# A change to a kernel

A Trainium2 kernel in Tile for eight cores. Each change is traced through the code before it is run; then its result is given, and at the end why.

## The inputs

From the reference program:

~~~python
D_MODEL = 1024
BATCH = 1
SEQ = 256
DEPTH = 2
RMS_EPS = 1e-6
ROPE_THETA = 500000.0
SSD_HEAD_DIM = 64
SSD_D_INNER = D_MODEL
SSD_HEADS = SSD_D_INNER // SSD_HEAD_DIM
SSD_GROUPS = 4
SSD_D_STATE = 128
SSD_CONV = 4
SSD_CHUNK = 256
SSD_CONV_DIM = SSD_D_INNER + 2 * SSD_GROUPS * SSD_D_STATE
DIL_PAIRS = ((128, 1), (512, 4), (2048, 16))
DIL_HEAD_DIM = 64
DIL_HEADS_PER_GROUP = 8
DIL_HEADS = DIL_HEADS_PER_GROUP * len(DIL_PAIRS)
DIL_QKV = DIL_HEADS * DIL_HEAD_DIM
DIL_OUT = DIL_HEADS_PER_GROUP * DIL_HEAD_DIM
MOBA_HEAD_DIM = 64
MOBA_WIDTH = D_MODEL
MOBA_HEADS = MOBA_WIDTH // MOBA_HEAD_DIM
MOBA_BLOCK = 256
MOBA_TOPK = 3
MOBA_Q_CHUNK = 16
EVEN_IN_SIZES = (SSD_D_INNER, SSD_CONV_DIM, SSD_HEADS, DIL_QKV, DIL_QKV, DIL_QKV, DIL_OUT)
EVEN_IN = sum(EVEN_IN_SIZES)
EVEN_MIX = SSD_D_INNER + DIL_OUT
ODD_IN = 4 * MOBA_WIDTH
N_EVEN = (DEPTH + 1) // 2
N_ODD = DEPTH // 2
kernel_name = "hybrid_ssd_dilated_moba_trunk"
~~~

The reference program's inputs, by name, type and shape, before any split over the cores:

~~~text
x: bfloat16 [1, 256, 1024]
even_norm_w: bfloat16 [1, 1024]
even_w_in: bfloat16 [1, 1024, 8208]
even_conv_w: bfloat16 [1, 2048, 4]
even_conv_b: bfloat16 [1, 2048]
even_dt_bias: bfloat16 [1, 16]
even_a_log: bfloat16 [1, 16]
even_d_skip: bfloat16 [1, 16]
even_ssd_norm_w: bfloat16 [1, 1024]
even_q_norm: bfloat16 [1, 64]
even_k_norm: bfloat16 [1, 64]
even_w_out: bfloat16 [1, 1536, 1024]
odd_norm_w: bfloat16 [1, 1024]
odd_w_in: bfloat16 [1, 1024, 4096]
odd_q_norm: bfloat16 [1, 64]
odd_k_norm: bfloat16 [1, 64]
odd_w_out: bfloat16 [1, 1024, 1024]
~~~

## The kernel

This version passes the check below.

~~~python
from contextlib import ExitStack
import ml_dtypes
import numpy as np
import concourse.bass as bass
from concourse import mybir
BF = mybir.dt.bfloat16
F32 = mybir.dt.float32
HF = mybir.dt.float16
ACT = mybir.ActivationFunctionType
ALU = mybir.AluOpType
AX = mybir.AxisListType
NEG = -1e30
EPS = 1e-6
def input_shard_spec():
    cores = ("core_a", "core_b", "hbm")
    return {
        "even_dt_bias": (None, cores),
        "even_a_log": (None, cores),
        "even_d_skip": (None, cores),
        "even_ssd_norm_w": (None, cores),
        "even_w_out": (None, None, cores),
        "odd_norm_w": (None, cores),
        "odd_w_out": (None, None, cores),
    }
def _tables():
    p = np.arange(128)[:, None]
    c = np.arange(128)[None, :]
    ident = (p == c).astype(np.float32)
    tri = (p <= c).astype(np.float32)
    ones = np.ones((128, 128), np.float32)
    strict = (p > c).astype(np.float32)
    mats = np.concatenate([ident, tri, ones, tri, strict], axis=1)
    d = p - c
    keep = [(d >= 0) & (d <= 63), (d >= 0) & (d <= 64), (d >= 1) & (d <= 64),
            (d >= 0) & (d % 2 == 0), (d >= 0) & (d % 8 == 0), d >= 0]
    masks = np.where(np.concatenate(keep, axis=1), 0.0, NEG).astype(np.float32)
    order = np.concatenate([2 * np.arange(128) + b for b in range(2)])
    inv = (500000.0 ** (-np.arange(8, dtype=np.float32) * 2.0 / 16)).astype(np.float32)
    rope = []
    for tok in (order, np.arange(256)):
        ang = tok.astype(np.float32)[:, None] * inv[None, :]
        co, si = np.cos(ang), np.sin(ang)
        cs = np.concatenate([co, co], axis=1).reshape(2, 128, 16)
        sn = np.concatenate([si, -si], axis=1).reshape(2, 128, 16)
        rope += [cs, sn]
    rope = np.stack(rope).transpose(2, 0, 1, 3).reshape(128, 128)
    return (
        mats.astype(np.float16),
        ident.astype(ml_dtypes.bfloat16),
        masks.astype(ml_dtypes.bfloat16),
        np.ascontiguousarray(rope.astype(np.float32)),
    )
def kernel(tc, ins, outs):
    nc = tc.nc
    mm = nc.tensor.matmul
    tp = nc.tensor.transpose
    V, S, G = nc.vector, nc.scalar, nc.gpsimd
    mats_np, identb_np, masks_np, rope_np = _tables()
    identb_d = nc.inline_tensor(identb_np, name="identb_tbl")
    mats_d = nc.inline_tensor(mats_np, name="mats_tbl")
    sel_np = np.zeros((8, 8), np.float32)
    for c in range(8):
        sel_np[c, c // 2 * 2:c // 2 * 2 + 2] = 1.0 / 256
    sel_d = nc.inline_tensor(sel_np, name="sel_tbl")
    masks_d = nc.inline_tensor(masks_np, name="masks_tbl")
    rope_d = nc.inline_tensor(rope_np, name="rope_tbl")
    groups = [list(range(8))]
    AG = "R p f -> S p R f"
    with ExitStack() as ctx:
        cp = ctx.enter_context(tc.sbuf_pool(name="cp", bufs=1))
        wk = ctx.enter_context(tc.sbuf_pool(name="wk", bufs=1))
        ps = ctx.enter_context(tc.tile_pool(name="ps", bufs=5, space=bass.MemoryType.PSUM))
        pacc = ctx.enter_context(tc.tile_pool(name="pacc", bufs=1, space=bass.MemoryType.PSUM))
        def bank(shape, dt=F32):
            return ps.tile(shape, dt, tag="ps", name="ps")
        ss_all = wk.tile([128, 8, 2], F32, name="ss_all")
        y_all = wk.tile([128, 8, 256], HF, name="y_all")
        o_all = wk.tile([64, 8, 256], HF, name="o_all")
        h1_all = [wk.tile([128, 8, 128], HF, name=f"h1_all{a}") for a in range(2)]
        ss1_all = wk.tile([128, 8, 2], F32, name="ss1_all")
        o1_all = [wk.tile([128, 8, 128], HF, name=f"o1_all{a}") for a in range(2)]
        fin_all = [wk.tile([128, 8, 128], BF, name=f"fin_all{a}") for a in range(2)]
        identb = cp.tile([128, 128], BF, name="identb")
        x_sb = wk.tile([128, 2, 1024], BF, name="x_sb")
        xr = ins["x"][0].rearrange("(a p) d -> p a d", p=128)
        mats = cp.tile([128, 640], HF, name="mats")
        rowA = cp.tile([1, 6], BF, name="rowA")
        rowQ = cp.tile([1, 4, 64], BF, name="rowQ")
        rowN = cp.tile([1, 2, 128], BF, name="rowN")
        cw = cp.tile([128, 3, 4], BF, name="cw")
        cb = cp.tile([1, 3, 128], BF, name="cb")
        nc.sync.dma_start(out=x_sb[:, 0, :], in_=xr[:, 0, :])
        nc.scalar.dma_start(out=identb[:], in_=identb_d[:, :])
        nc.scalar.dma_start(out=x_sb[:, 1, :], in_=xr[:, 1, :])
        S.preload_act_table_set("natural_log_exp_and_others")
        nc.scalar.dma_start(out=mats[:], in_=mats_d[:, :])
        ident = mats[:, 0:128]
        tri = mats[:, 128:256]
        T01 = mats[:, 128:384]
        ones = mats[:, 256:384]
        m01 = mats[:, 128:512]
        strict = mats[:, 512:640]
        pid = nc.sync.partition_id()
        par = pid // 2
        gpid = nc.gpsimd.partition_id()
        gpar = gpid // 2
        def load(eng, name, shape, src, dt=BF, pool=cp):
            t = pool.tile(shape, dt, name=name)
            eng.dma_start(out=t[:], in_=src)
            return t
        nw0 = load(G, "nw0", [128, 8], ins["even_norm_w"][0].rearrange("(p k) -> p k", k=8))
        cwr, cbr = ins["even_conv_w"][0], ins["even_conv_b"]
        G.dma_start(out=cw[:, 0, :], in_=cwr[bass.ds(gpid * 128, 128), :])
        G.dma_start(out=cw[:, 1:3, :], in_=cwr[1024:2048, :].rearrange("(j c) k -> c j k", j=2)[bass.ds(gpar * 128, 128), :, :])
        rope = load(G, "rope", [128, 4, 2, 16], rope_d[:, :].rearrange("p (a b c) -> p a b c", a=4, b=2), dt=F32)
        G.dma_start(out=cb[:, 0, :], in_=cbr[:, bass.ds(gpid * 128, 128)])
        G.dma_start(out=cb[:, 1:3, :], in_=cbr[:, 1024:2048].rearrange("o (j c) -> o j c", j=2)[:, :, bass.ds(gpar * 128, 128)])
        G.dma_start(out=rowN[:, 0, :], in_=ins["even_ssd_norm_w"][0:1, :])
        G.dma_start(out=rowN[:, 1, :], in_=ins["odd_norm_w"][0:1, :])
        for i, n in enumerate(("odd_q_norm", "odd_k_norm")):
            G.dma_start(out=rowQ[:, 2 + i, :], in_=ins[n][0:1, :])
        w0 = ins["even_w_in"][0]
        w0r = w0.rearrange("(p k) f -> p k f", k=8)
        w0h = w0[:, 3088:8208].rearrange("(p k) (j f) -> p k j f", k=8, f=512)
        wh = wk.tile([128, 8, 10, 64], BF, name="wh")
        wxbc = wk.tile([128, 3, 8, 128], BF, name="wxbc")
        wdt = wk.tile([128, 8, 2], BF, name="wdt")
        wz = wk.tile([128, 8, 128], BF, name="wz")
        def load_head(j):
            nc.sync.dma_start(out=wh[:, :, j, :], in_=w0h[:, :, j, bass.ds(pid * 64, 64)])
        nc.sync.dma_start(out=wdt[:], in_=w0r[:, :, bass.ds(pid * 2 + 3072, 2)])
        nc.sync.dma_start(out=wxbc[:, 0], in_=w0r[:, :, bass.ds(pid * 128 + 1024, 128)])
        nc.sync.dma_start(out=rowA[:, 0:2], in_=ins["even_dt_bias"][0:1, :])
        nc.sync.dma_start(out=rowA[:, 2:4], in_=ins["even_a_log"][0:1, :])
        nc.sync.dma_start(out=wxbc[:, 1], in_=w0r[:, :, bass.ds(par * 128 + 2048, 128)])
        nc.sync.dma_start(out=rowA[:, 4:6], in_=ins["even_d_skip"][0:1, :])
        nc.sync.dma_start(out=rowQ[:, 0, :], in_=ins["even_q_norm"][0:1, :])
        nc.sync.dma_start(out=wxbc[:, 2], in_=w0r[:, :, bass.ds(par * 128 + 2560, 128)])
        nc.sync.dma_start(out=rowQ[:, 1, :], in_=ins["even_k_norm"][0:1, :])
        for j in range(6):
            load_head(j)
        nc.sync.dma_start(out=wz[:], in_=w0r[:, :, bass.ds(pid * 128, 128)])
        masks = load(nc.sync, "masks", [128, 768], masks_d[:, :])
        sel = load(nc.sync, "sel", [128, 8], sel_d[bass.ds(pid, 1), :].broadcast_to([128, 8]), dt=F32)
        for j in (9, 6, 7, 8):
            load_head(j)
        x_own = load(nc.sync, "x_own", [128, 2, 128], xr[:, :, bass.ds(pid * 128, 128)])
        w_o0 = ins["even_w_out"][0]
        wo0 = load(nc.sync, "wo0", [128, 8, 128], w_o0[0:1024, :].rearrange("(r p) f -> p r f", p=128))
        wo0o = load(nc.sync, "wo0o", [64, 8, 128], w_o0[1024:1536, :].rearrange("(r p) f -> p r f", p=64))
        w1 = wk.tile([128, 8, 4, 128], BF, name="w1")
        w1r = ins["odd_w_in"][0].rearrange("(r p) (j f) -> p r j f", p=128, f=1024)
        wo1 = cp.tile([128, 8, 128], BF, name="wo1")
        def load_w1(j):
            nc.sync.dma_start(out=w1[:, :, j, :], in_=w1r[:, :, j, bass.ds(pid * 128, 128)])
        load_w1(0)
        cc = ctx.enter_context(
            tc.collective(
                replica_groups=groups,
                shared_outs=[ss_all[:], y_all[:], o_all[:], ss1_all[:]]
                + [t[:] for t in h1_all + o1_all + fin_all],
                sems=10,
            )
        )
        sems = list(cc.sems)
        def gather(i, dst, src, pat=AG):
            inc = cc.remote_dma_broadcast_einops(dst, src, remote_sem=sems[i], repeat=pat)
            cc.wait_inc(sems[i], inc, acquire=[dst])
        raw = wk.tile([128, 3, 259], HF, name="raw")
        qz = wk.tile([128, 2, 256], HF, name="qz")
        qz1 = wk.tile([128, 2, 256], HF, name="qz1")
        wrm = cp.tile([128, 512], BF, name="wrm")
        nhalf = cp.tile([128, 6], F32, name="nhalf")
        V.memset(wrm[:], 0.0)
        V.memset(nhalf[:], -0.5)
        V.memset(raw[:, :, 0:3], 0.0)
        V.memset(qz[:], 0.0)
        V.memset(qz1[:], 0.0)
        xaT = pacc.tile([128, 512], F32, name="xaT")
        pscs = [pacc.tile([128, 512], F32, tag=f"xa{a}", name=f"psc{a}") for a in range(2)]
        nw0f = cp.tile([128, 8], F32, name="nw0f")
        identf = cp.tile([128, 128], F32, name="identf")
        E = mybir.EngineType
        ctx.enter_context(tc.manual_schedule(engines={E.PE, E.DVE, E.Activation, E.Pool}))
        def warm(n):
            for _ in range(n):
                mm(xaT[:], wrm[:, 0:128], wrm[:], start=True, stop=True)
        ss0 = wk.tile([128, 2], F32, name="ss0")
        junk = wk.tile([128, 2, 1024], BF, name="junk")
        hT = wk.tile([128, 8, 256], HF, name="hT")
        pT = [bank([128, 4, 256], BF) for _ in range(2)]
        warm(6)
        for a in range(2):
            S.activation(junk[:, a, :], x_sb[:, a, :], ACT.Square, accum_out=ss0[:, a:a + 1])
            xv = x_sb[:, a, :].rearrange("t (p k) -> t k p", k=8)
            for k in range(8):
                tp(pT[k // 4][:, k % 4, 128 * a:128 * a + 128], xv[:, k, :], identb[:])
        V.tensor_copy(identf[:], identb[:])
        V.tensor_copy(nw0f[:], nw0[:])
        msr = wk.tile([128, 2, 2], F32, name="msr")
        ms0, r0 = msr[:, 0, :], msr[:, 1, :]
        rdiag = wk.tile([128, 2, 128], HF, name="rdiag")
        warm(6)
        def evac_h(k, eng):
            if eng is S:
                S.activation(hT[:, k, :], pT[k // 4][:, k % 4, :], ACT.Copy, scale=nw0f[:, k:k + 1])
            else:
                V.tensor_scalar(hT[:, k, :], pT[k // 4][:, k % 4, :], nw0f[:, k:k + 1], None, ALU.mult)
        evac_h(0, V)
        V.tensor_scalar(ms0, ss0[:], 1.0 / 1024, EPS, ALU.mult, ALU.add)
        S.activation(r0, ms0, ACT.Ln)
        S.activation(r0, r0, ACT.Exp, scale=-0.5)
        for k in (1, 2, 3):
            evac_h(k, V)
        for a in range(2):
            V.tensor_scalar(rdiag[:, a, :], ident, r0[:, a:a + 1], None, ALU.mult)
        for k in (5, 6, 7):
            evac_h(k, S)
        evac_h(4, V)
        hTp = hT[:].rearrange("p k (m b) -> p k b m", b=2)
        cwf = cp.tile([128, 3, 4], F32, name="cwf")
        V.tensor_copy(cwf[:], cw[:])
        diag = wk.tile([128, 3, 4, 128], HF, name="diag")
        for k in range(4):
            V.tensor_scalar(diag[:, 0, k, :], ident, cwf[:, 0, k:k + 1], None, ALU.mult)
            G.tensor_scalar(diag[:, 2, k, :], ident, cwf[:, 2, k:k + 1], None, ALU.mult)
        pdt = bank([128, 2, 2])
        for a in range(2):
            for k in range(8):
                mm(pdt[:, a, :], hT[:, k, 128 * a:128 * a + 128], wdt[:, k, :], start=k == 0, stop=k == 7)
        R0b = wk.tile([128, 256], F32, name="R0b")
        pR = bank([128, 256])
        mm(pR[:], ones, rdiag[:].rearrange("p a c -> p (a c)"), start=True, stop=True)
        S.copy(R0b[:], pR[:])
        pxs = [bank([128, 1, 256])]
        for k in range(8):
            mm(pxs[0][:, 0, :], wxbc[:, 0, k, :], hT[:, k, :], start=k == 0, stop=k == 7)
        bc = bank([128, 4])
        orow = ones[0:1, :]
        mm(bc[:, 0:4], orow, rowA[:, 0:4], start=True, stop=True)
        V.tensor_tensor(raw[:, 0, 3:259], pxs[0][:, 0, :], R0b[:], ALU.mult)
        bca = cp.tile([128, 4], F32, name="bca")
        V.tensor_copy(bca[:], bc[:])
        dtb = bca[:, 0:2]
        aneg = wk.tile([128, 2], F32, name="aneg")
        S.activation(aneg[:], bca[:, 2:4], ACT.Exp)
        dv = wk.tile([128, 2, 2], F32, name="dv")
        for a in range(2):
            V.scalar_tensor_tensor(dv[:, a, :], pdt[:, a, :], r0[:, a:a + 1], dtb, ALU.mult, ALU.add)
        dab = wk.tile([128, 4], F32, name="dab")
        dvf = dv[:].rearrange("p a h -> p (a h)")
        V.scalar_tensor_tensor(dab[:], dvf, -1.0, dvf, ALU.mult, ALU.max)
        S.activation(dab[:], dab[:], ACT.Exp, scale=-1.0)
        S.activation(dab[:], dab[:], ACT.Ln, bias=1.0)
        S.preload_act_table_set("exp_and_others")
        for k in range(4):
            V.tensor_scalar(diag[:, 1, k, :], ident, cwf[:, 1, k:k + 1], None, ALU.mult)
        dts = wk.tile([128, 2, 2], F32, name="dts")
        dtsf = dts[:].rearrange("p a h -> p (a h)")
        V.scalar_tensor_tensor(dtsf, dvf, 0.0, dab[:], ALU.max, ALU.add)
        av = wk.tile([128, 2, 2], F32, name="av")
        V.scalar_tensor_tensor(av[:], dts[:], -1.0, aneg[:].unsqueeze(1).broadcast_to([128, 2, 2]), ALU.mult, ALU.mult)
        av16 = wk.tile([128, 2, 2], HF, name="av16")
        G.tensor_copy(av16[:], av[:])
        dth = wk.tile([128, 2, 2], F32, name="dth")
        G.tensor_scalar(dth[:].rearrange("p a h -> p (a h)"), dtsf, 0.125, None, ALU.mult)
        pxs.append(bank([128, 2, 256]))
        for k in range(8):
            mm(pxs[1][:, 0, :], wxbc[:, 1, k, :], hT[:, k, :], start=k == 0, stop=k == 7)
        for k in range(8):
            mm(pxs[1][:, 1, :], wxbc[:, 2, k, :], hT[:, k, :], start=k == 0, stop=k == 7)
        act = wk.tile([128, 3, 256], HF, name="act")
        thc = wk.tile([128, 3, 256], F32, name="thc")
        onesr = mats[0:1, 256:384].unsqueeze(1).broadcast_to([1, 2, 128])
        def conv_mm(pc, j, jj):
            for k in range(4):
                mm(pc[:, jj, :], diag[:, j, k, :], raw[:, j, k:k + 256], start=k == 0, stop=False)
            mm(pc[:, jj, :], cb[0:1, j, :], onesr, start=False, stop=True)
        V.tensor_tensor(raw[:, 1, 3:259], pxs[1][:, 0, :], R0b[:], ALU.mult)
        V.tensor_tensor(raw[:, 2, 3:259], pxs[1][:, 1, :], R0b[:], ALU.mult)
        Ls = []
        for h in range(2):
            L = wk.tile([128, 2, 128], HF, name=f"L{h}")
            V.tensor_scalar(L[:, 0, :], strict, av[:, 0, h:h + 1], None, ALU.mult)
            V.tensor_scalar(L[:, 1, :], strict, av[:, 1, h:h + 1], None, ALU.mult)
            Ls.append(L)
        pcx = bank([128, 1, 256])
        conv_mm(pcx, 0, 0)
        S.activation(thc[:, 0:1, :], pcx[:], ACT.Tanh, scale=0.5)
        Es = []
        for h in range(2):
            L = Ls[h]
            pd = bank([128, 384])
            mm(pd[:, 0:256], L[:, 0, :], T01, start=True, stop=False)
            mm(pd[:, 128:256], av16[:, 1, h:h + 1].broadcast_to([128, 128]), tri, start=False, stop=False)
            mm(pd[:, 256:384], L[:, 1, :], tri, start=False, stop=True)
            e = wk.tile([128, 384], HF, name=f"E{h}")
            S.activation(e[:], pd[:], ACT.Exp)
            Es.append(e)
        def rope_tables(l, nh, rows):
            cwt = cp.tile([128, 2, 2, nh, 16], F32, name=f"cwt{l}")
            swt = cp.tile([128, 2, 2, nh, 16], F32, name=f"swt{l}")
            w32 = cp.tile([128, 2, 16], F32, name=f"w32{l}")
            G.tensor_scalar(w32[:, 0, :], rows[:, 0:16], 0.125, None, ALU.mult)
            G.tensor_copy(w32[:, 1, :], rows[:, 64:80])
            for u in range(2):
                for v in range(2):
                    n, b = (u, v) if l == 0 else (v, u)
                    for i, t in enumerate((cwt, swt)):
                        G.tensor_tensor(t[:, u, v],
                                        rope[:, 2 * l + i, b, :].unsqueeze(1).broadcast_to([128, nh, 16]),
                                        w32[:, n, :].unsqueeze(1).broadcast_to([128, nh, 16]), ALU.mult)
            return cwt, swt
        def col_weight(l, rows):
            wq = cp.tile([128, 1], F32, name=f"wq{l}")
            n = rows.shape[1]
            V.scalar_tensor_tensor(wq[:], rows[:, n - 2:n - 1], 0.125, rows[:, n - 1:n], ALU.mult, ALU.mult)
            V.memset(wq[0:16, :], 1.0)
            V.memset(wq[64:80, :], 1.0)
            return wq
        class Norm:
            def __init__(self, name, src, tables, wide=0):
                self.src = src
                self.n = n = src.shape[1]
                self.w = n + wide
                self.cwt, self.swt = [t.rearrange("p a h e -> p (a h) e") for t in tables]
                self.sq = wk.tile([128, n, 64], F32, name=f"sq{name}")
                self.ssq = wk.tile([128, self.w], F32, name=f"ssq{name}")
                self.rs = wk.tile([128, self.w], F32, name=f"rs{name}")
                self.ra = wk.tile([128, n, 16], F32, name=f"ra{name}")
                self.rb = wk.tile([128, n, 16], F32, name=f"rb{name}")
                self.rc = wk.tile([128, n, 16], F32, name=f"rc{name}")
                self.out = wk.tile([128, n, 64], HF, name=f"qn{name}")
            def square(self):
                S.activation(self.sq[:], self.src, ACT.Square)
            def turn(self):
                V.tensor_tensor(self.ra[:], self.src[:, :, 0:16], self.cwt, ALU.mult)
                V.tensor_tensor(self.rb[:], self.src[:, :, 0:16], self.swt, ALU.mult)
            def total(self):
                V.tensor_reduce(self.ssq[:, 0:self.n], self.sq[:], AX.X, ALU.add)
            def scale(self, eps):
                V.scalar_tensor_tensor(self.ssq[:, 0:self.n], self.ssq[:, 0:self.n], 1.0 / 64, eps, ALU.mult, ALU.add)
                G.tensor_tensor(self.rs[:], self.ssq[:], nhalf[:, 0:self.w], ALU.pow)
            def join(self):
                G.tensor_tensor(self.rc[:, :, 0:8], self.ra[:, :, 0:8], self.rb[:, :, 8:16], ALU.add)
                G.tensor_tensor(self.rc[:, :, 8:16], self.ra[:, :, 8:16], self.rb[:, :, 0:8], ALU.add)
            def finish(self):
                n = self.n
                V.tensor_tensor(self.out[:, :, 16:64], self.src[:, :, 16:64], self.rs[:, 0:n].unsqueeze(2).broadcast_to([128, n, 48]), ALU.mult)
                V.tensor_tensor(self.out[:, :, 0:16], self.rc[:], self.rs[:, 0:n].unsqueeze(2).broadcast_to([128, n, 16]), ALU.mult)
        bc2 = bank([128, 258])
        mm(bc2[:, 0:128], orow, rowQ[:, 0:2, :].rearrange("o a e -> o (a e)"), start=True, stop=False)
        mm(bc2[:, 128:256], orow, rowA[:, 4:6].unsqueeze(2).broadcast_to([1, 2, 64]), start=False, stop=False)
        for i in range(2):
            for hh in range(2):
                mm(bc2[64 * hh:64 * hh + 64, 256 + i:257 + i], rowQ[:, i, :], orow[:, 0:1], start=False, stop=i == 1)
        bcs = cp.tile([128, 258], F32, name="bcs")
        S.copy(bcs[:], bc2[:])
        cwt0, swt0 = rope_tables(0, 3, bcs)
        xsT, BT, CT = act[:, 0, :], act[:, 1, :], act[:, 2, :]
        V.scalar_tensor_tensor(act[:, 0:1, :], thc[:, 0:1, :], 1.0, pcx[:], ALU.add, ALU.mult)
        ddiag = wk.tile([128, 128], HF, name="ddiag")
        V.scalar_tensor_tensor(ddiag[:], bcs[:, 128:256], 0.5, ident, ALU.mult, ALU.mult)
        pperm = bank([128, 2, 2])
        idv = identf[:].rearrange("p (m b) -> p b m", b=2)
        for a in range(2):
            for b in range(2):
                mm(pperm[64 * a:64 * a + 64, b, :], idv[:, b], msr[:, :, a], start=True, stop=True)
        rh = wk.tile([128, 4], F32, name="rh")
        r0h = rh[:, 0:2]
        V.tensor_scalar(r0h, r0, 0.5, None, ALU.mult)
        V.tensor_scalar(rh[:, 2:4], pperm[:, :, 1], 0.5, None, ALU.mult)
        eps0 = wk.tile([128, 2, 3], F32, name="eps0")
        V.tensor_scalar(eps0[:], pperm[:, :, 0].unsqueeze(2).broadcast_to([128, 2, 3]), EPS, None, ALU.mult)
        eps0f = eps0[:].rearrange("p b h -> p (b h)")
        pcb2 = bank([128, 2, 256])
        def project(n):
            t = bank([128, 6, 64])
            for b in range(2):
                for k in range(8):
                    mm(t[:, 3 * b:3 * b + 3, :], hTp[:, k, b], wh[:, k, 3 * n:3 * n + 3, :], start=k == 0, stop=k == 7)
            return t
        conv_mm(pcb2, 1, 0)
        conv_mm(pcb2, 2, 1)
        S.activation(thc[:, 1:3, :], pcb2[:], ACT.Tanh, scale=0.5)
        pxt = bank([128, 2, 128], HF)
        for a in range(2):
            tp(pxt[:, a, :], xsT[:, 128 * a:128 * a + 128], ident)
        xdt = wk.tile([128, 2, 2, 64], HF, name="xdt")
        V.tensor_tensor(xdt[:], pxt[:].rearrange("p a (h e) -> p a h e", h=2), dth[:].unsqueeze(3).broadcast_to([128, 2, 2, 64]), ALU.mult)
        nq = Norm("q0", project(0)[:], (cwt0[:, 0], swt0[:, 0]))
        nq.square()
        V.scalar_tensor_tensor(act[:, 1:3, :], thc[:, 1:3, :], 1.0, pcb2[:], ALU.add, ALU.mult)
        pcb = bank([128, 384])
        mm(pcb[:, 0:256], BT[:, 0:128], CT, start=True, stop=False)
        mm(pcb[:, 256:384], BT[:, 128:256], CT[:, 128:256], start=False, stop=True)
        pn = bank([128, 132])
        mm(pn[:, 0:128], orow, rowQ[:, 2:4, :].rearrange("o a e -> o (a e)"), start=True, stop=False)
        for i in range(2):
            mm(pn[:, 128 + i:129 + i], rowN[:, i, :], orow[:, 0:1], start=False, stop=False)
        for i in range(2):
            for hh in range(2):
                mm(pn[64 * hh:64 * hh + 64, 130 + i:131 + i], rowQ[:, 2 + i, :], orow[:, 0:1], start=False, stop=i == 1)
        bcn = cp.tile([128, 132], F32, name="bcn")
        S.copy(bcn[:], pn[:])
        snw, nw1 = bcn[:, 128:129], bcn[:, 129:130]
        cbm = wk.tile([128, 384], HF, name="cbm")
        V.tensor_tensor(cbm[:], pcb[:], m01, ALU.mult)
        M = []
        for h in range(2):
            m = wk.tile([128, 384], HF, name=f"M{h}")
            V.tensor_tensor(m[:], cbm[:], Es[h][:], ALU.mult)
            M.append(m)
        nk = Norm("k0", project(1)[:], (cwt0[:, 1], swt0[:, 1]))
        nk.square()
        pz = bank([128, 2, 128])
        for a in range(2):
            for k in range(8):
                mm(pz[:, a, :], hT[:, k, 128 * a:128 * a + 128], wz[:, k, :], start=k == 0, stop=k == 7)
        thz = wk.tile([128, 2, 128], F32, name="thz")
        for a in range(2):
            S.activation(thz[:, a, :], pz[:, a, :], ACT.Tanh, scale=r0h[:, a:a + 1])
        nq.turn()
        nq.total()
        nq.join()
        nq.scale(eps0f)
        nk.turn()
        nk.total()
        nk.join()
        nk.scale(eps0f)
        py = bank([128, 2, 128])
        for a in range(2):
            mm(py[:, a, :], xsT[:, 128 * a:128 * a + 128], ddiag[:], start=True, stop=False)
            for h in range(2):
                hs = slice(64 * h, 64 * h + 64)
                mm(py[:, a, hs], M[h][:, 128 * a:128 * a + 128], xdt[:, 0, h, :], start=False, stop=a == 0 and h == 1)
                if a == 1:
                    mm(py[:, a, hs], M[h][:, 256:384], xdt[:, 1, h, :], start=False, stop=h == 1)
        for b in range(2):
            lo = 128 * (1 - b)
            mm(pscs[b][:, 0:256], identb[:], masks[:, lo:lo + 256], start=True, stop=False)
            mm(pscs[b][:, 256:512], identb[:], masks[:, 384:640], start=False, stop=False)
        sz = wk.tile([128, 2, 128], F32, name="sz")
        V.scalar_tensor_tensor(sz[:], thz[:], 1.0, pz[:], ALU.add, ALU.mult)
        yg = wk.tile([128, 2, 128], F32, name="yg")
        ssy = wk.tile([128, 2], F32, name="ssy")
        for a in range(2):
            V.scalar_tensor_tensor(yg[:, a, :], py[:, a, :], r0[:, a:a + 1], sz[:, a, :], ALU.mult, ALU.mult)
            S.activation(junk[:, a, 0:128], yg[:, a, :], ACT.Square, accum_out=ssy[:, a:a + 1])
        V.memset(w1[0:1, 0, 1:3, 0:1], 0.0)
        gather(0, ss_all[:], ssy[:])
        load_w1(1)
        load_w1(2)
        nq.finish()
        wq0 = col_weight(0, bcs)
        pvs = []
        def project_v(b):
            pv = bank([128, 4, 64])
            for k in range(8):
                mm(pv[:], hTp[:, k, b], wh[:, k, 6:10, :], start=k == 0, stop=k == 7)
            pvs.append(pv)
        project_v(0)
        pqT = bank([128, 4, 256], HF)
        qkT = wk.tile([128, 4, 256], HF, name="qkT")
        def transposed(nrm, i):
            for b in range(2):
                ts = slice(128 * b, 128 * b + 128)
                tp(pqT[:, i, ts], nrm.out[:, 3 * b:3 * b + 2, :].rearrange("p h e -> p (h e)"), ident)
                tp(pqT[0:64, 2 + i, ts], nrm.out[:, 3 * b + 2, :], ident)
        transposed(nq, 0)
        project_v(1)
        V.tensor_scalar(qz[0:64, 0, :], pqT[0:64, 0, :], wq0[0:64, :], None, ALU.mult)
        S.activation(qz[64:128, 1, :], pqT[64:128, 0, :], ACT.Copy, scale=wq0[64:128, :])
        nk.finish()
        V.tensor_scalar(qkT[0:64, 2, :], pqT[0:64, 2, :], wq0[0:64, :], None, ALU.mult)
        transposed(nk, 1)
        vs = wk.tile([128, 2, 3, 64], HF, name="vs")
        sg = wk.tile([128, 2, 64], F32, name="sg")
        thg = wk.tile([128, 2, 64], F32, name="thg")
        S.activation(vs[:, 0], pvs[0][:, 0:3, :], ACT.Copy, scale=rh[:, 2:3])
        S.copy(qkT[:, 1, :], pqT[:, 1, :])
        V.tensor_copy(qkT[0:64, 3, :], pqT[0:64, 3, :])
        S.activation(thg[:, 0, :], pvs[0][:, 3, :], ACT.Tanh, scale=rh[:, 2:3])
        S.activation(thg[:, 1, :], pvs[1][:, 3, :], ACT.Tanh, scale=rh[:, 3:4])
        ssw = wk.tile([128, 2, 8], F32, name="ssw")
        ssg = wk.tile([128, 2], F32, name="ssg")
        for a in range(2):
            V.tensor_tensor_reduce(out=ssw[:, a, :], in0=ss_all[:, :, a], in1=sel[:], op0=ALU.mult, op1=ALU.add,
                                   scale=1.0, scalar=4 * EPS, accum_out=ssg[:, a:a + 1])
        rho = wk.tile([128, 2], F32, name="rho")
        G.tensor_tensor(rho[:], ssg[:], nhalf[:, 0:2], ALU.pow)
        for b in range(2):
            V.scalar_tensor_tensor(sg[:, b, :], thg[:, b, :], 1.0, pvs[b][:, 3, :], ALU.add, ALU.mult)
        for b in range(2):
            ts = slice(128 * b, 128 * b + 128)
            psc = pscs[b]
            mm(psc[:, 0:256], qz[:, 0, ts], qkT[:, 1, :], start=False, stop=False)
            mm(psc[:, 256:384], qz[:, 1, ts], qkT[:, 1, ts], start=False, stop=False)
            mm(psc[:, 384:512], qkT[0:64, 2, ts], qkT[0:64, 3, ts], start=False, stop=True)
        Ps, dens = [], []
        den = wk.tile([128, 2], F32, name="den0")
        for b in range(2):
            nm = wk.tile([128, 1], F32, name=f"nm{b}")
            V.tensor_reduce(nm[:], pscs[b][:], AX.X, ALU.max, negate=True)
            P = wk.tile([128, 4, 128], HF, name=f"P{b}")
            S.activation(P[:].rearrange("p a c -> p (a c)"), pscs[b][:], ACT.Exp, bias=nm[:], accum_out=den[:, b:b + 1])
            Ps.append(P)
        yn = wk.tile([128, 2, 128], HF, name="yn")
        pyT = bank([128, 2, 128], HF)
        for a in range(2):
            V.tensor_scalar(yn[:, a, :], yg[:, a, :], rho[:, a:a + 1], None, ALU.mult)
            tp(pyT[:, a, :], yn[:, a, :], ident)
        yT = wk.tile([128, 256], HF, name="yT")
        V.tensor_scalar(yT[:], pyT[:].rearrange("p a t -> p (a t)"), snw, None, ALU.mult)
        gather(1, y_all[:], yT[:])
        S.activation(vs[:, 1], pvs[1][:, 0:3, :], ACT.Copy, scale=rh[:, 3:4])
        rden = wk.tile([128, 2], F32, name="rden")
        V.reciprocal(rden[:], den[:])
        V.scalar_tensor_tensor(rden[:], rden[:], 2.0, rh[:, 2:4], ALU.mult, ALU.mult)
        V.tensor_tensor(sg[:], sg[:], rden[:].unsqueeze(2).broadcast_to([128, 2, 64]), ALU.mult)
        pPTs = []
        for b in range(2):
            pPT = bank([128, 4, 128], HF)
            for j in range(4):
                tp(pPT[:, j, :], Ps[b][:, j, :], ident)
            pPTs.append(pPT)
        PTs = []
        for b in range(2):
            PT = wk.tile([128, 4, 128], HF, name=f"PT{b}")
            (V.tensor_copy if b == 0 else S.copy)(PT[:], pPTs[b][:])
            PTs.append(PT)
        oT = wk.tile([64, 256], HF, name="oT")
        oTv = oT[:].rearrange("p (m b) -> p b m", b=2)
        pos = bank([128, 2, 64])
        poT = bank([64, 2, 128], HF)
        for b in range(2):
            PT = PTs[b]
            mm(pos[:, b, :], PT[:, 0, :], vs[:, 0, 0, :], start=True, stop=False)
            mm(pos[:, b, :], PT[:, 1, :], vs[:, 1, 0, :], start=False, stop=False)
            mm(pos[:, b, :], PT[:, 2, :], vs[:, b, 1, :], start=False, stop=False)
            mm(pos[:, b, :], PT[:, 3, :], vs[:, b, 2, :], start=False, stop=True)
        og = wk.tile([128, 2, 64], HF, name="og")
        V.tensor_tensor(og[:], pos[:], sg[:], ALU.mult)
        for b in range(2):
            tp(poT[:, b, :], og[:, b, :], ident)
        V.tensor_copy(oTv, poT[:])
        V.memset(w1[0:1, 0, 3, 0:1], 0.0)
        gather(2, o_all[:], oT[:])
        load_w1(3)
        cwt1, swt1 = rope_tables(1, 2, bcn)
        wq1 = col_weight(1, bcn)
        xa = [pacc.tile([128, 512], F32, tag=f"xa{a}", name=f"xa{a}") for a in range(2)]
        xa = [t[:, 0:128] for t in xa]
        xTs = [bank([128, 128])[:] for _ in range(2)]
        for a in range(2):
            ts = slice(128 * a, 128 * a + 128)
            mm(xTs[a], x_own[:, a, :], identb[:], start=True, stop=False)
            mm(xa[a], identb[:], x_own[:, a, :], start=True, stop=False)
        for a in range(2):
            ts = slice(128 * a, 128 * a + 128)
            for r in range(8):
                mm(xTs[a], wo0[:, r, :], y_all[:, r, ts], start=False, stop=False)
        warm(4)
        h1T = wk.tile([128, 256], HF, name="h1T")
        sq1 = wk.tile([128, 256], HF, name="sq1")
        pss = bank([128, 2])
        for a in range(2):
            ts = slice(128 * a, 128 * a + 128)
            for r in range(8):
                mm(xTs[a], wo0o[:, r, :], o_all[:, r, ts], start=False, stop=r == 7)
            V.tensor_scalar(h1T[:, ts], xTs[a], nw1, None, ALU.mult)
            S.activation(sq1[:, ts], xTs[a], ACT.Square)
            gather(3 + a, h1_all[a][:], h1T[:, ts])
        for a in range(2):
            ts = slice(128 * a, 128 * a + 128)
            mm(pss[:, a:a + 1], sq1[:, ts], ones[:, 0:1], start=True, stop=True)
        ss1 = wk.tile([128, 2], F32, name="ss1")
        V.tensor_copy(ss1[:], pss[:])
        V.memset(wo1[0:1, 0, 0:1], 0.0)
        warm(5)
        gather(5, ss1_all[:], ss1[:])
        nc.sync.dma_start(out=wo1[:], in_=ins["odd_w_out"][0].rearrange("(r p) f -> p r f", p=128))
        pqT1 = bank([128, 2, 256], HF)
        kT1 = wk.tile([128, 256], HF, name="kT1")
        v1 = wk.tile([128, 2, 128], HF, name="v1")
        norms = []
        pvg = []
        for a in range(2):
            p1 = bank([128, 4, 64])
            for r in range(8):
                mm(p1[:].rearrange("p (j h) e -> p j (h e)", j=2), h1_all[a][:, r, :], w1[:, r, 0:2], start=r == 0, stop=r == 7)
            norms.append(Norm(f"1{a}", p1[:], (cwt1[:, a], swt1[:, a]), 2 if a == 0 else 0))
            norms[a].square()
            norms[a].turn()
            if a == 0:
                ms1 = norms[0].ssq[:, 4:6]
                V.tensor_reduce(ms1, ss1_all[:].rearrange("p r a -> p a r"), AX.X, ALU.add)
                V.tensor_scalar(ms1, ms1, 1.0 / 1024, EPS, ALU.mult, ALU.add)
                eps1 = wk.tile([128, 2], F32, name="eps1")
                V.tensor_scalar(eps1[:], ms1, EPS, None, ALU.mult)
            norms[a].total()
            norms[a].join()
            norms[a].scale(eps1[:, a:a + 1].broadcast_to([128, 4]))
        r1 = norms[0].rs[:, 4:6]
        for a in range(2):
            p1 = bank([128, 2, 128])
            for r in range(8):
                mm(p1[:], h1_all[a][:, r, :], w1[:, r, 2:4], start=r == 0, stop=r == 7)
            pvg.append(p1)
        def add_l0(a):
            ts = slice(128 * a, 128 * a + 128)
            for r in range(8):
                mm(xa[a], y_all[:, r, ts], wo0[:, r, :], start=False, stop=False)
            for r in range(8):
                mm(xa[a], o_all[:, r, ts], wo0o[:, r, :], start=False, stop=False)
        add_l0(0)
        r1h = wk.tile([128, 2], F32, name="r1h")
        pscs, Ps, dens, sg1, thgs = [], [], [], [], []
        for a in range(2):
            ts = slice(128 * a, 128 * a + 128)
            n = 128 * (a + 1)
            norms[a].finish()
            qn = norms[a].out
            for j in range(2):
                tp(pqT1[:, j, ts], qn[:, 2 * j:2 * j + 2, :].rearrange("p h e -> p (h e)"), ident)
            if a == 0:
                V.tensor_scalar(r1h[:], r1, 0.5, None, ALU.mult)
                for aa in range(2):
                    V.tensor_scalar(v1[:, aa, :], pvg[aa][:, 0, :], r1h[:, aa:aa + 1], None, ALU.mult)
            V.tensor_scalar(qz1[0:64, 0, ts], pqT1[0:64, 0, ts], wq1[0:64, :], None, ALU.mult)
            S.copy(kT1[:, ts], pqT1[:, 1, ts])
            S.activation(qz1[64:128, 1, ts], pqT1[64:128, 0, ts], ACT.Copy, scale=wq1[64:128, :])
            psc = bank([128, 2, n])
            for h in range(2):
                mm(psc[:, h, n - 128:n], identb[:], masks[:, 640:768], start=h == 0, stop=False)
            for h in range(2):
                for j in range(a + 1):
                    js = slice(128 * j, 128 * j + 128)
                    mm(psc[:, h, js], qz1[:, h, ts], kT1[:, js], start=False, stop=h == 1 and j == a)
            pscs.append(psc)
            thg = wk.tile([128, 128], F32, name=f"thg1{a}")
            S.activation(thg[:], pvg[a][:, 1, :], ACT.Tanh, scale=r1h[:, a:a + 1])
            thgs.append(thg)
        for a in range(2):
            n = 128 * (a + 1)
            psc = pscs[a]
            nm = wk.tile([128, 2], F32, name=f"nm1{a}")
            V.tensor_reduce(nm[:], psc[:], AX.X, ALU.max, negate=True)
            P = wk.tile([128, 2, n], HF, name=f"P1{a}")
            den = wk.tile([128, 2], F32, name=f"den1{a}")
            for h in range(2):
                S.activation(P[:, h, :], psc[:, h, :], ACT.Exp, bias=nm[:, h:h + 1], accum_out=den[:, h:h + 1])
            Ps.append(P)
            dens.append(den)
        for a in range(2):
            sgt = wk.tile([128, 2, 64], F32, name=f"sg1{a}")
            V.scalar_tensor_tensor(sgt[:].rearrange("p h e -> p (h e)"), thgs[a][:], 1.0, pvg[a][:, 1, :], ALU.add, ALU.mult)
            sg1.append(sgt)
        add_l0(1)
        o1T = wk.tile([128, 256], HF, name="o1T")
        for a in range(2):
            ts = slice(128 * a, 128 * a + 128)
            n = 128 * (a + 1)
            pPT = bank([128, 2, n], HF)
            PT = wk.tile([128, 2, n], HF, name=f"PT1{a}")
            for h in range(2):
                for j in range(a + 1):
                    js = slice(128 * j, 128 * j + 128)
                    tp(pPT[:, h, js], Ps[a][:, h, js], ident)
            if a == 0:
                V.tensor_copy(PT[:], pPT[:])
            else:
                V.tensor_copy(PT[:, 0, :], pPT[:, 0, :])
                S.copy(PT[:, 1, :], pPT[:, 1, :])
            rden = wk.tile([128, 2], F32, name=f"rden1{a}")
            V.reciprocal(rden[:], dens[a][:])
            V.tensor_scalar(rden[:], rden[:], r1[:, a:a + 1], None, ALU.mult)
            V.tensor_tensor(sg1[a][:], sg1[a][:], rden[:].unsqueeze(2).broadcast_to([128, 2, 64]), ALU.mult)
            po = bank([128, 2, 64])
            for h in range(2):
                for j in range(a + 1):
                    js = slice(128 * j, 128 * j + 128)
                    mm(po[:, h, :], PT[:, h, js], v1[:, j, 64 * h:64 * h + 64], start=j == 0, stop=j == a)
            og = wk.tile([128, 2, 64], HF, name=f"og1{a}")
            V.tensor_tensor(og[:], po[:], sg1[a][:], ALU.mult)
            poT = bank([128, 128], HF)
            tp(poT[:], og[:].rearrange("p h e -> p (h e)"), ident)
            V.tensor_copy(o1T[:, ts], poT[:])
            gather(6 + a, o1_all[a][:], o1T[:, ts])
        fin = wk.tile([128, 2, 128], BF, name="fin")
        for a in range(2):
            for r in range(8):
                mm(xa[a], o1_all[a][:, r, :], wo1[:, r, :], start=False, stop=r == 7)
            V.tensor_copy(fin[:, a, :], xa[a])
            gather(8 + a, fin_all[a][:], fin[:, a, :])
            (nc.sync, nc.scalar)[a].dma_start(out=outs[0][0, 128 * a:128 * a + 128, :], in_=fin_all[a][:].rearrange("p r d -> p (r d)"))
~~~

## The check

Each version is built for the chip and then run in the instruction-level simulator with its race detector on. The run must end, and the outputs must be finite and agree with the reference within bounds. A version can fail by a data race, a semaphore race, a deadlock, NaN or inf, wrong values, a read of memory that it has not written, or a refusal by the build. The simulator fills memory that was never written with NaN and refuses most reads of bytes that still belong to an earlier tile. Tile gives a tile its slot at its first write; tiles of one tag take their slots in the order in which the code first writes them, while other ready work may be reordered; a deadlock over slots is found when the kernel is built.

## Change 1, to the kernel above

~~~diff
--- before.py
+++ after.py
@@ -272,21 +272,29 @@
         act = wk.tile([128, 3, 256], HF, name="act")
         thc = wk.tile([128, 3, 256], F32, name="thc")
         onesr = mats[0:1, 256:384].unsqueeze(1).broadcast_to([1, 2, 128])
-        def conv_mm(pc, j, jj):
+        def conv_bias(pc, j, jj):
+            mm(pc[:, jj, :], cb[0:1, j, :], onesr, start=jj == 0, stop=False)
+        def conv_mm(pc, j, jj, last):
             for k in range(4):
-                mm(pc[:, jj, :], diag[:, j, k, :], raw[:, j, k:k + 256], start=k == 0, stop=False)
-            mm(pc[:, jj, :], cb[0:1, j, :], onesr, start=False, stop=True)
+                mm(pc[:, jj, :], diag[:, j, k, :], raw[:, j, k:k + 256], start=False, stop=last and k == 3)
         V.tensor_tensor(raw[:, 1, 3:259], pxs[1][:, 0, :], R0b[:], ALU.mult)
         V.tensor_tensor(raw[:, 2, 3:259], pxs[1][:, 1, :], R0b[:], ALU.mult)
+        pcx = bank([128, 1, 256])
+        conv_bias(pcx, 0, 0)
+        conv_mm(pcx, 0, 0, True)
+        S.activation(thc[:, 0:1, :], pcx[:], ACT.Tanh, scale=0.5)
+        pcb2 = bank([128, 2, 256])
+        conv_bias(pcb2, 1, 0)
+        conv_bias(pcb2, 2, 1)
+        conv_mm(pcb2, 1, 0, False)
+        conv_mm(pcb2, 2, 1, True)
+        S.activation(thc[:, 1:3, :], pcb2[:], ACT.Tanh, scale=0.5)
         Ls = []
         for h in range(2):
             L = wk.tile([128, 2, 128], HF, name=f"L{h}")
             V.tensor_scalar(L[:, 0, :], strict, av[:, 0, h:h + 1], None, ALU.mult)
             V.tensor_scalar(L[:, 1, :], strict, av[:, 1, h:h + 1], None, ALU.mult)
             Ls.append(L)
-        pcx = bank([128, 1, 256])
-        conv_mm(pcx, 0, 0)
-        S.activation(thc[:, 0:1, :], pcx[:], ACT.Tanh, scale=0.5)
         Es = []
         for h in range(2):
             L = Ls[h]
@@ -341,9 +349,9 @@
             def scale(self, eps):
                 V.scalar_tensor_tensor(self.ssq[:, 0:self.n], self.ssq[:, 0:self.n], 1.0 / 64, eps, ALU.mult, ALU.add)
                 G.tensor_tensor(self.rs[:], self.ssq[:], nhalf[:, 0:self.w], ALU.pow)
-            def join(self):
-                G.tensor_tensor(self.rc[:, :, 0:8], self.ra[:, :, 0:8], self.rb[:, :, 8:16], ALU.add)
-                G.tensor_tensor(self.rc[:, :, 8:16], self.ra[:, :, 8:16], self.rb[:, :, 0:8], ALU.add)
+            def join(self, eng=G):
+                eng.tensor_tensor(self.rc[:, :, 0:8], self.ra[:, :, 0:8], self.rb[:, :, 8:16], ALU.add)
+                eng.tensor_tensor(self.rc[:, :, 8:16], self.ra[:, :, 8:16], self.rb[:, :, 0:8], ALU.add)
             def finish(self):
                 n = self.n
                 V.tensor_tensor(self.out[:, :, 16:64], self.src[:, :, 16:64], self.rs[:, 0:n].unsqueeze(2).broadcast_to([128, n, 48]), ALU.mult)
@@ -373,27 +381,58 @@
         eps0 = wk.tile([128, 2, 3], F32, name="eps0")
         V.tensor_scalar(eps0[:], pperm[:, :, 0].unsqueeze(2).broadcast_to([128, 2, 3]), EPS, None, ALU.mult)
         eps0f = eps0[:].rearrange("p b h -> p (b h)")
-        pcb2 = bank([128, 2, 256])
-        def project(n):
-            t = bank([128, 6, 64])
-            for b in range(2):
-                for k in range(8):
-                    mm(t[:, 3 * b:3 * b + 3, :], hTp[:, k, b], wh[:, k, 3 * n:3 * n + 3, :], start=k == 0, stop=k == 7)
-            return t
-        conv_mm(pcb2, 1, 0)
-        conv_mm(pcb2, 2, 1)
-        S.activation(thc[:, 1:3, :], pcb2[:], ACT.Tanh, scale=0.5)
+        def project(t, n, b):
+            for k in range(8):
+                mm(t[:, 3 * b:3 * b + 3, :], hTp[:, k, b], wh[:, k, 3 * n:3 * n + 3, :], start=k == 0, stop=k == 7)
+        V.scalar_tensor_tensor(act[:, 1:3, :], thc[:, 1:3, :], 1.0, pcb2[:], ALU.add, ALU.mult)
+        pq = bank([128, 6, 64])
+        project(pq, 0, 0)
         pxt = bank([128, 2, 128], HF)
         for a in range(2):
             tp(pxt[:, a, :], xsT[:, 128 * a:128 * a + 128], ident)
         xdt = wk.tile([128, 2, 2, 64], HF, name="xdt")
         V.tensor_tensor(xdt[:], pxt[:].rearrange("p a (h e) -> p a h e", h=2), dth[:].unsqueeze(3).broadcast_to([128, 2, 2, 64]), ALU.mult)
-        nq = Norm("q0", project(0)[:], (cwt0[:, 0], swt0[:, 0]))
-        nq.square()
-        V.scalar_tensor_tensor(act[:, 1:3, :], thc[:, 1:3, :], 1.0, pcb2[:], ALU.add, ALU.mult)
         pcb = bank([128, 384])
         mm(pcb[:, 0:256], BT[:, 0:128], CT, start=True, stop=False)
         mm(pcb[:, 256:384], BT[:, 128:256], CT[:, 128:256], start=False, stop=True)
+        project(pq, 0, 1)
+        nq = Norm("q0", pq[:], (cwt0[:, 0], swt0[:, 0]))
+        nq.square()
+        cbm = wk.tile([128, 384], HF, name="cbm")
+        V.tensor_tensor(cbm[:], pcb[:], m01, ALU.mult)
+        M = []
+        for h in range(2):
+            m = wk.tile([128, 384], HF, name=f"M{h}")
+            V.tensor_tensor(m[:], cbm[:], Es[h][:], ALU.mult)
+            M.append(m)
+        py = bank([128, 2, 128])
+        for a in range(2):
+            mm(py[:, a, :], xsT[:, 128 * a:128 * a + 128], ddiag[:], start=True, stop=False)
+            for h in range(2):
+                hs = slice(64 * h, 64 * h + 64)
+                mm(py[:, a, hs], M[h][:, 128 * a:128 * a + 128], xdt[:, 0, h, :], start=False, stop=a == 0 and h == 1)
+                if a == 1:
+                    mm(py[:, a, hs], M[h][:, 256:384], xdt[:, 1, h, :], start=False, stop=h == 1)
+        pk = bank([128, 6, 64])
+        for b in range(2):
+            project(pk, 1, b)
+        nk = Norm("k0", pk[:], (cwt0[:, 1], swt0[:, 1]))
+        nk.square()
+        pz = bank([128, 2, 128])
+        for a in range(2):
+            for k in range(8):
+                mm(pz[:, a, :], hT[:, k, 128 * a:128 * a + 128], wz[:, k, :], start=k == 0, stop=k == 7)
+        thz = wk.tile([128, 2, 128], F32, name="thz")
+        for a in range(2):
+            S.activation(thz[:, a, :], pz[:, a, :], ACT.Tanh, scale=r0h[:, a:a + 1])
+        nq.turn()
+        nq.total()
+        nq.join()
+        nq.scale(eps0f)
+        nk.turn()
+        nk.total()
+        nk.join()
+        nk.scale(eps0f)
         pn = bank([128, 132])
         mm(pn[:, 0:128], orow, rowQ[:, 2:4, :].rearrange("o a e -> o (a e)"), start=True, stop=False)
         for i in range(2):
@@ -404,38 +443,6 @@
         bcn = cp.tile([128, 132], F32, name="bcn")
         S.copy(bcn[:], pn[:])
         snw, nw1 = bcn[:, 128:129], bcn[:, 129:130]
-        cbm = wk.tile([128, 384], HF, name="cbm")
-        V.tensor_tensor(cbm[:], pcb[:], m01, ALU.mult)
-        M = []
-        for h in range(2):
-            m = wk.tile([128, 384], HF, name=f"M{h}")
-            V.tensor_tensor(m[:], cbm[:], Es[h][:], ALU.mult)
-            M.append(m)
-        nk = Norm("k0", project(1)[:], (cwt0[:, 1], swt0[:, 1]))
-        nk.square()
-        pz = bank([128, 2, 128])
-        for a in range(2):
-            for k in range(8):
-                mm(pz[:, a, :], hT[:, k, 128 * a:128 * a + 128], wz[:, k, :], start=k == 0, stop=k == 7)
-        thz = wk.tile([128, 2, 128], F32, name="thz")
-        for a in range(2):
-            S.activation(thz[:, a, :], pz[:, a, :], ACT.Tanh, scale=r0h[:, a:a + 1])
-        nq.turn()
-        nq.total()
-        nq.join()
-        nq.scale(eps0f)
-        nk.turn()
-        nk.total()
-        nk.join()
-        nk.scale(eps0f)
-        py = bank([128, 2, 128])
-        for a in range(2):
-            mm(py[:, a, :], xsT[:, 128 * a:128 * a + 128], ddiag[:], start=True, stop=False)
-            for h in range(2):
-                hs = slice(64 * h, 64 * h + 64)
-                mm(py[:, a, hs], M[h][:, 128 * a:128 * a + 128], xdt[:, 0, h, :], start=False, stop=a == 0 and h == 1)
-                if a == 1:
-                    mm(py[:, a, hs], M[h][:, 256:384], xdt[:, 1, h, :], start=False, stop=h == 1)
         for b in range(2):
             lo = 128 * (1 - b)
             mm(pscs[b][:, 0:256], identb[:], masks[:, lo:lo + 256], start=True, stop=False)
@@ -482,6 +489,7 @@
         V.tensor_copy(qkT[0:64, 3, :], pqT[0:64, 3, :])
         S.activation(thg[:, 0, :], pvs[0][:, 3, :], ACT.Tanh, scale=rh[:, 2:3])
         S.activation(thg[:, 1, :], pvs[1][:, 3, :], ACT.Tanh, scale=rh[:, 3:4])
+        S.activation(vs[:, 1], pvs[1][:, 0:3, :], ACT.Copy, scale=rh[:, 3:4])
         ssw = wk.tile([128, 2, 8], F32, name="ssw")
         ssg = wk.tile([128, 2], F32, name="ssg")
         for a in range(2):
@@ -513,11 +521,6 @@
         yT = wk.tile([128, 256], HF, name="yT")
         V.tensor_scalar(yT[:], pyT[:].rearrange("p a t -> p (a t)"), snw, None, ALU.mult)
         gather(1, y_all[:], yT[:])
-        S.activation(vs[:, 1], pvs[1][:, 0:3, :], ACT.Copy, scale=rh[:, 3:4])
-        rden = wk.tile([128, 2], F32, name="rden")
-        V.reciprocal(rden[:], den[:])
-        V.scalar_tensor_tensor(rden[:], rden[:], 2.0, rh[:, 2:4], ALU.mult, ALU.mult)
-        V.tensor_tensor(sg[:], sg[:], rden[:].unsqueeze(2).broadcast_to([128, 2, 64]), ALU.mult)
         pPTs = []
         for b in range(2):
             pPT = bank([128, 4, 128], HF)
@@ -529,6 +532,10 @@
             PT = wk.tile([128, 4, 128], HF, name=f"PT{b}")
             (V.tensor_copy if b == 0 else S.copy)(PT[:], pPTs[b][:])
             PTs.append(PT)
+        rden = wk.tile([128, 2], F32, name="rden")
+        V.reciprocal(rden[:], den[:])
+        V.scalar_tensor_tensor(rden[:], rden[:], 2.0, rh[:, 2:4], ALU.mult, ALU.mult)
+        V.tensor_tensor(sg[:], sg[:], rden[:].unsqueeze(2).broadcast_to([128, 2, 64]), ALU.mult)
         oT = wk.tile([64, 256], HF, name="oT")
         oTv = oT[:].rearrange("p (m b) -> p b m", b=2)
         pos = bank([128, 2, 64])
@@ -560,7 +567,6 @@
             ts = slice(128 * a, 128 * a + 128)
             for r in range(8):
                 mm(xTs[a], wo0[:, r, :], y_all[:, r, ts], start=False, stop=False)
-        warm(4)
         h1T = wk.tile([128, 256], HF, name="h1T")
         sq1 = wk.tile([128, 256], HF, name="sq1")
         pss = bank([128, 2])
@@ -577,7 +583,6 @@
         ss1 = wk.tile([128, 2], F32, name="ss1")
         V.tensor_copy(ss1[:], pss[:])
         V.memset(wo1[0:1, 0, 0:1], 0.0)
-        warm(5)
         gather(5, ss1_all[:], ss1[:])
         nc.sync.dma_start(out=wo1[:], in_=ins["odd_w_out"][0].rearrange("(r p) f -> p r f", p=128))
         pqT1 = bank([128, 2, 256], HF)
@@ -591,7 +596,6 @@
                 mm(p1[:].rearrange("p (j h) e -> p j (h e)", j=2), h1_all[a][:, r, :], w1[:, r, 0:2], start=r == 0, stop=r == 7)
             norms.append(Norm(f"1{a}", p1[:], (cwt1[:, a], swt1[:, a]), 2 if a == 0 else 0))
             norms[a].square()
-            norms[a].turn()
             if a == 0:
                 ms1 = norms[0].ssq[:, 4:6]
                 V.tensor_reduce(ms1, ss1_all[:].rearrange("p r a -> p a r"), AX.X, ALU.add)
@@ -599,8 +603,9 @@
                 eps1 = wk.tile([128, 2], F32, name="eps1")
                 V.tensor_scalar(eps1[:], ms1, EPS, None, ALU.mult)
             norms[a].total()
-            norms[a].join()
             norms[a].scale(eps1[:, a:a + 1].broadcast_to([128, 4]))
+            norms[a].turn()
+            norms[a].join(V)
         r1 = norms[0].rs[:, 4:6]
         for a in range(2):
             p1 = bank([128, 2, 128])
@@ -613,7 +618,6 @@
                 mm(xa[a], y_all[:, r, ts], wo0[:, r, :], start=False, stop=False)
             for r in range(8):
                 mm(xa[a], o_all[:, r, ts], wo0o[:, r, :], start=False, stop=False)
-        add_l0(0)
         r1h = wk.tile([128, 2], F32, name="r1h")
         pscs, Ps, dens, sg1, thgs = [], [], [], [], []
         for a in range(2):
@@ -625,11 +629,10 @@
                 tp(pqT1[:, j, ts], qn[:, 2 * j:2 * j + 2, :].rearrange("p h e -> p (h e)"), ident)
             if a == 0:
                 V.tensor_scalar(r1h[:], r1, 0.5, None, ALU.mult)
-                for aa in range(2):
-                    V.tensor_scalar(v1[:, aa, :], pvg[aa][:, 0, :], r1h[:, aa:aa + 1], None, ALU.mult)
             V.tensor_scalar(qz1[0:64, 0, ts], pqT1[0:64, 0, ts], wq1[0:64, :], None, ALU.mult)
             S.copy(kT1[:, ts], pqT1[:, 1, ts])
-            S.activation(qz1[64:128, 1, ts], pqT1[64:128, 0, ts], ACT.Copy, scale=wq1[64:128, :])
+            V.tensor_scalar(qz1[64:128, 1, ts], pqT1[64:128, 0, ts], wq1[64:128, :], None, ALU.mult)
+            V.tensor_scalar(v1[:, a, :], pvg[a][:, 0, :], r1h[:, a:a + 1], None, ALU.mult)
             psc = bank([128, 2, n])
             for h in range(2):
                 mm(psc[:, h, n - 128:n], identb[:], masks[:, 640:768], start=h == 0, stop=False)
@@ -656,7 +659,6 @@
             sgt = wk.tile([128, 2, 64], F32, name=f"sg1{a}")
             V.scalar_tensor_tensor(sgt[:].rearrange("p h e -> p (h e)"), thgs[a][:], 1.0, pvg[a][:, 1, :], ALU.add, ALU.mult)
             sg1.append(sgt)
-        add_l0(1)
         o1T = wk.tile([128, 256], HF, name="o1T")
         for a in range(2):
             ts = slice(128 * a, 128 * a + 128)
@@ -687,6 +689,8 @@
             tp(poT[:], og[:].rearrange("p h e -> p (h e)"), ident)
             V.tensor_copy(o1T[:, ts], poT[:])
             gather(6 + a, o1_all[a][:], o1T[:, ts])
+        add_l0(0)
+        add_l0(1)
         fin = wk.tile([128, 2, 128], BF, name="fin")
         for a in range(2):
             for r in range(8):
~~~

### Trace

1. Hunks in order.
 - `conv_mm` splits into `conv_bias` (opens the bank) and `conv_mm(..., last)`. `pcx` and `pcb2` (tag `ps`, 5 slots) and their tanh move ahead of the `L` loop.
 - `join` gains `eng=G`.
 - `project(t, n, b)` takes its tile. The `act[:, 1:3]` write moves up, `pq` is filled in two halves, and `cbm`, `M`, `py` go before `pk`, `pz`. `pn`/`bcn` go after `nk.scale`.
 - `vs[:, 1]` moves up; `rden` and the `sg` scaling move below the `PT` copies.
 - `warm(4)` and `warm(5)` go.
 - Layer 1: `total`, `scale`, `turn`, `join(V)`.
 - `v1` is written per `a`; the upper half of `qz1` goes to VectorE.
 - `add_l0(0)` and `add_l0(1)` go after gathers 6 and 7.

2. Does bias first keep the convolution sum? For `pcx`, jj=0: `start=jj == 0` is True, so 256 columns are overwritten; four taps with `start=False` then add, and k=3 stops. For `pcb2`, j=1, jj=0 starts and clears the written bits of the whole 2 KiB bank on four quadrants, setting those of columns 0-255. j=2, jj=1 has `start=False` on columns 256-511, whose bits are clear, so it overwrites. The Trainium skill's PSUM page states exactly this: one `first_mm`, later groups on disjoint columns. Eight taps then add. No later start falls in that bank before its readers, so the sums hold. The jj=0 half has no stop of its own; the skill says `last_mm` has no observable effect on hardware.

3. Operands at the new place: `raw[:, 0]` is written after `pxs[0]`, and `raw[:, 1]`, `raw[:, 2]` immediately above `pcx`. `diag[:, 0]` and `diag[:, 2]` come from the early loop on VectorE and GpSimd, `diag[:, 1]` after the table preload. `cb` is loaded near the top. All writers precede their readers in the code.

4. Can five slots deadlock with `pcb2` early? First-write order is now pxs1, pcx, pcb2, pd0, pd1, bc2, pperm, pq, pxt, pcb, py, pk, pz, pn, pv0, pqT, pv1.
 - At pd1: pcx and pcb2 are live; pd0 is freed by its Exp, earlier in the code. At most four with pd1.
 - At bc2: pcx, pcb2, perhaps pd1. `S.copy(bcs[:], bc2[:])` frees bc2 without anything later.
 - At pperm: pcx is freed by the `act[:, 0:1]` line above it.
 - At pq: pcb2 is freed by the moved `act[:, 1:3]` line above it; pperm is freed by `rh`, `eps0`.
 - At pcb: pq, with pxt freed by `xdt`.

5. The tighter stretch: py lives to `yg`, pq to `nq.finish()`, pk to `nk.finish()`, pz to `sz`. At py: pq live, pcb freed by `cbm` above. At pk: pq, py. At pz: pq, py, pk. At pn: pq, py, pk, pz, so pn is the fifth. Its slot was freed by an earlier reader, and pn's matmuls need no later instruction. `S.copy(bcn[:], pn[:])` frees it. Then `sz` frees pz, `yg` frees py, `nq.finish()` frees pq before `project_v(0)`. pv0, pqT and pv1 fit beside pk. The stretch exactly fills five and does not close a cycle.

6. Does splitting `project` lose half of `pq`? b=0 writes columns 0-191 with k=0 starting and k=7 stopping. `pxt` and `pcb` are in other banks. b=1 starts again, clearing bits but not data; b=0 is already complete and gets no further adds. `Norm("q0", pq[:], ...)` is built after both halves. `nq.square()` follows them.

7. Engine order around `py`: PE runs pq b=0, pxt, pcb, pq b=1, py. `py` waits for `M`, whose VectorE chain is `act[:, 1:3]`, `xdt`, `cbm`, `M0`, `M1`, each needing only work earlier in the code. `Es` comes from Exp instructions earlier on ScalarE. VectorE has no earlier wait on `pk` or `pz`, since `nq.turn` and `nk.turn` come after. No circular wait. Readers of `bcn` (`snw` at `yT`, `nw1`, `rope_tables(1, ...)`, `col_weight(1, ...)`) all follow the moved copy.

8. `vs[:, 1]`: `pvs[1]` was filled by `project_v(1)` and `rh[:, 3:4]` is old, so the read is sound; readers of `vs` are in `pos`. `rden`: `den` still names `den0`, both columns written by Exp; `sg` is scaled before `og`. `pPTs` do not need it.

9. Removing `warm`: it writes only `xaT`, which no instruction reads, so no data edge is carried by it. `wo1` still has the memset before its DMA.

10. Layer 1 norm, a=0: `ms1` goes into `ssq[:, 4:6]`, `total` fills 0:4, `scale` then raises six columns to -0.5. All are written first. a=1: width 4, and `eps1` exists. `turn` writes `ra`, `rb`, then `join(V)` reads them on the same engine. The DRAIN does not make that read-after-write safe by itself, per the skill's VectorE page; Tile tracks these tiles and emits the wait. Both inputs start at partition 0, so the different-quadrant hang does not apply.

11. Layer 1 slots: `pqT1` is called early but first written at `tp`. Order: p1 twice, pvg twice, pqT1, psc0, psc1. `norms[0].finish()` precedes pqT1, so it fits beside four. psc0: the second p1, pvg0, pvg1, pqT1, itself: five. psc1: the second finish has freed that p1, again five. Moving `add_l0` uses no `ps` slot.

12. `V.tensor_scalar(qz1[64:128, 1, ts], pqT1[64:128, 0, ts], wq1[64:128, :], ...)`: one PSUM input, an fp32 per-partition scalar in SBUF, fp16 SBUF output, all at partition 64; legal. ScalarE's copy of `pqT1` shares the bank; Tile's bank tracking serializes it. `v1[:, a, :]` for a=0 and 1 is written before `po` reads j ≤ a, with `r1h` made at a=0.

13. Does `xa` survive the delay? It is opened by `start=True` with `x_own`; its two banks belong to `pacc` tags `xa0`, `xa1`, whose score tiles were read earlier. No other matmul enters them. `add_l0` then 8 matmuls over `o1_all` add with `start=False`, and r=7 precedes `V.tensor_copy(fin...)`. `y_all` and `o_all` are each the destination of one gather only. Gather order 0 to 9 and semaphores are unchanged.

14. Weighing: no step ends in a fault. The riskiest access is the second-half bias in `pcb2`, closed by `start=jj == 0` opening the bank once; next is `pn` as fifth live bank, closed by `S.copy(bcn[:], pn[:])`. The forecast is that the run should end with matching values.

Verdict before the run: it passes the check (chance of passing: 90 in 100).

### Result

The version passed the check.

## Why change 1 passed

A near version read memory that it had not written, or went out of bounds:

~~~text
concourse.bass_interp.WorkerFailure: Worker process crashed during simulation: 1 (exit code 1), 2 (exit code 1), 3 (exit code 1), 4 (exit code 1), 5 (exit code 1), 6 (exit code 1), 7 (exit code 1), 8 (exit code 1)
Worker 1 raised RuntimeError: Attempt to read data for sbuf tensor raw_185 (id: 37) accessed memory that's partially uninitialized
(The other workers' errors are in this exception's `raised`, and on stderr.)
~~~

From that version to this one:

~~~diff
--- before.py
+++ after.py
@@ -278,4 +278,6 @@
             for k in range(4):
                 mm(pc[:, jj, :], diag[:, j, k, :], raw[:, j, k:k + 256], start=False, stop=last and k == 3)
+        V.tensor_tensor(raw[:, 1, 3:259], pxs[1][:, 0, :], R0b[:], ALU.mult)
+        V.tensor_tensor(raw[:, 2, 3:259], pxs[1][:, 1, :], R0b[:], ALU.mult)
         pcx = bank([128, 1, 256])
         conv_bias(pcx, 0, 0)
@@ -288,5 +290,4 @@
         conv_mm(pcb2, 2, 1, True)
         S.activation(thc[:, 1:3, :], pcb2[:], ACT.Tanh, scale=0.5)
-        V.tensor_tensor(raw[:, 2, 3:259], pxs[1][:, 1, :], R0b[:], ALU.mult)
         Ls = []
         for h in range(2):
~~~

The place most easily broken is the early convolution. `conv_mm` reads `raw[:, j, k:k + 256]` for j = 1 and 2, and in this version `pcx` and `pcb2` are issued before the `L` loop. What keeps it right is that both writers, `V.tensor_tensor(raw[:, 1, 3:259], pxs[1][:, 0, :], R0b[:], ALU.mult)` and the same line for `raw[:, 2, 3:259]`, stand above those matmuls.

Tile takes dependencies from the traced access history, so a read traced before its write has no write to wait for.

The near version shows this. It has the `raw[:, 2]` write after the `pcb2` tanh and, in the lines that differ, no `raw[:, 1]` write before `conv_mm(pcb2, 1, 0, False)`. At the reads only columns 0 to 2 of those planes are written, by `V.memset(raw[:, :, 0:3], 0.0)`; the message says `raw_185` is "partially uninitialized". Which of the two planes was read first is not named; likely j = 1, the earlier in the code.

The bias-first accumulation also holds: `start=jj == 0` opens the `pcb2` bank once, and plane 2 overwrites columns whose bits are clear, as the PSUM page states.

On a chip. No chip run of this version is shown, and a pass in the simulator leaves that open.

The trace in hindsight. The forecast was right. Step 3 decided it: it places the writes of `raw[:, 1]` and `raw[:, 2]` "immediately above `pcx`", which is the difference from the near version. Step 14 ranks the bias and the fifth bank as riskiest and does not name this read.

Step 5's count holds: at `pn` the live tiles are pq, py, pk, pz and pn, which is five, and with pk still live after `nq.finish()`, `sz` and `yg`, the later tiles pv0, pqT and pv1 make only four, so its no-cycle claim stands. Step 11 overcounts once, in "it fits beside four": after `norms[0].finish()` only the second p1, pvg0 and pvg1 are live, so pqT1 is the fourth tile; its later counts of five are right and its conclusion stands.

The pass settles the slot doubts of steps 4, 5 and 11 at the build, and the accumulation in steps 2 and 13 in the simulator only.

To carry over. When matmuls are moved earlier in a Tile kernel, check for each plane they read that its writer is still traced above them; a memset of only the padding columns leaves the rest unwritten.
